# A change to a kernel

A Trainium2 kernel in raw Bass for eight cores. Each change is traced through the code before it is run; then its result is given, and at the end why.

## The inputs

From the reference program:

~~~python
D_MODEL = 2048
BATCH = 1
SEQ = 256
DEPTH = 1
HEAD_DIM = 128
MIX_WIDTH = D_MODEL
DIFF_WIDTH = MIX_WIDTH // 4
DIL_WIDTH = MIX_WIDTH - DIFF_WIDTH
N_DIL_HEADS = DIL_WIDTH // HEAD_DIM
DIL_CONFIGS = ((128, 1), (512, 4), (2048, 16))
DIL_BLOCK = 64
DIFF_QK_DIM = 64
DIFF_V_DIM = 2 * DIFF_QK_DIM
N_DIFF_HEADS = DIFF_WIDTH // DIFF_V_DIM
DIFF_QK_WIDTH = N_DIFF_HEADS * 2 * DIFF_QK_DIM
IN_WIDTH = 3 * DIL_WIDTH + 2 * DIFF_QK_WIDTH + DIFF_WIDTH
Q_BLOCK = 128
ROPE_THETA = 500000.0
ROPE_FRACTION = 4
PEER_HEADS = 8
PEER_N_KEYS = 128
PEER_N_EXPERTS = PEER_N_KEYS * PEER_N_KEYS
PEER_KEY_DIM = 256
PEER_TOPK = 16
PEER_TOKEN_BLOCK = 64
LN_EPS = 1e-5
NEG_BIG = -1e30
DEEPNORM_ALPHA = (2.0 * DEPTH) ** 0.25
DEEPNORM_BETA = (8.0 * DEPTH) ** -0.25
kernel_name = "hybrid_dilated_diffattn_peer_encoder_layer"
_drawn_inputs = setup_inputs
def setup_inputs(seed: int = 0) -> dict:
    key = jax.random.key(seed)
    ks = jax.random.split(key, 20)
    f32 = jnp.float32
    def nrm(k, shape, scale):
        return jax.random.normal(k, shape, f32) * scale
    col_scale = jnp.concatenate([
        jnp.ones((2 * DIL_WIDTH,), f32), jnp.full((DIL_WIDTH,), DEEPNORM_BETA, f32),
        jnp.ones((2 * DIFF_QK_WIDTH,), f32), jnp.full((DIFF_WIDTH,), DEEPNORM_BETA, f32)])
    return {
        "x": nrm(ks[0], (BATCH, SEQ, D_MODEL), 1.0),
        "ln_emb_g": 1.0 + nrm(ks[1], (D_MODEL,), 0.02),
        "ln_emb_b": nrm(ks[2], (D_MODEL,), 0.02),
        "w_in": nrm(ks[3], (DEPTH, D_MODEL, IN_WIDTH), D_MODEL ** -0.5) * col_scale,
        "dil_norm_g": 1.0 + nrm(ks[4], (DEPTH, HEAD_DIM), 0.02),
        "lambda_q1": nrm(ks[5], (DEPTH, DIFF_QK_DIM), 0.1),
        "lambda_k1": nrm(ks[6], (DEPTH, DIFF_QK_DIM), 0.1),
        "lambda_q2": nrm(ks[7], (DEPTH, DIFF_QK_DIM), 0.1),
        "lambda_k2": nrm(ks[8], (DEPTH, DIFF_QK_DIM), 0.1),
        "subln_g": 1.0 + nrm(ks[9], (DEPTH, DIFF_V_DIM), 0.02),
        "w_out": nrm(ks[10], (DEPTH, MIX_WIDTH, D_MODEL), MIX_WIDTH ** -0.5 * DEEPNORM_BETA),
        "ln1_g": 1.0 + nrm(ks[11], (DEPTH, D_MODEL), 0.02),
        "ln1_b": nrm(ks[12], (DEPTH, D_MODEL), 0.02),
        "peer_w_query": nrm(ks[13], (DEPTH, D_MODEL, PEER_HEADS * PEER_KEY_DIM), D_MODEL ** -0.5),
        "peer_sub_keys": nrm(ks[14], (DEPTH, PEER_HEADS, 2, PEER_N_KEYS, PEER_KEY_DIM // 2), (PEER_KEY_DIM // 2) ** -0.5),
        "peer_u": nrm(ks[15], (DEPTH, PEER_N_EXPERTS, D_MODEL), D_MODEL ** -0.5),
        "peer_v": nrm(ks[16], (DEPTH, PEER_N_EXPERTS, D_MODEL), DEEPNORM_BETA),
        "ln2_g": 1.0 + nrm(ks[17], (DEPTH, D_MODEL), 0.02),
        "ln2_b": nrm(ks[18], (DEPTH, D_MODEL), 0.02),
    }
def setup_inputs(seed=0):
    import zlib
    import numpy as np
    out = dict(_drawn_inputs(seed))
    spreads = {}
    factors = {'lambda_q1': 8.0, 'subln_g': 3.18, 'ln2_g': 2.822, 'ln2_b': 2.841}
    for name, (base, spread) in spreads.items():
        noise = np.random.default_rng([zlib.crc32(name.encode()), seed]).standard_normal(out[name].shape)
        drawn = base * np.exp(spread * noise) if base else spread * noise
        out[name] = __import__('jax').numpy.asarray(drawn.astype(out[name].dtype))
    for name, factor in factors.items():
        out[name] = (out[name] * factor).astype(out[name].dtype)
    return out
~~~

## The kernel

This version passes the check below. Parts that the changes do not touch are left out, as marked.

~~~python
import math
import numpy as np
import concourse.bass as bass
from concourse import mybir
from concourse.alu_op_type import AluOpType as ALU
F32 = mybir.dt.float32
F32R = mybir.dt.float32r
U32 = mybir.dt.uint32
ACT = mybir.ActivationFunctionType
AX_X = mybir.AxisListType.X
CORES = 8
P = 128
D = 2048
S = 256
OWN = S // CORES
T = S // P
KT = D // P
N = P // OWN
W = D // N
PER = W // P
DH = 128
DIL_HEADS = 12
DIFF_HEADS = 4
HEADS = DIL_HEADS + DIFF_HEADS
GROUPS = HEADS // N
DIFF_DQ = 64
ROPE_THETA = 500000.0
HALF_DIL = DH // 4 // 2
HALF_DIFF = DIFF_DQ // 4 // 2
ROPE_W = 2 * HALF_DIL + 2 * HALF_DIFF
ROT = 2 * HALF_DIL
REST = DH - ROT
MAP_ROT, MAP_REST = ROT // 2, REST // 2
HEADS_ROT = PER * ROT
DIL_CONFIGS = ((128, 1), (512, 4), (2048, 16))
PEER_HEADS = 8
N_KEYS = 128
TOPK = 16
UNITS = PEER_HEADS // N
PICKS = UNITS * TOPK
LN_EPS = 1e-5
ALPHA = 2.0 ** 0.25
LAM_INIT = 0.8 - 0.6 * math.exp(-0.0)
LOWEST = -3.0e38
assert MAP_ROT == 2 * HALF_DIFF and HEADS_ROT == P and DIFF_HEADS == N and GROUPS == PER
TILES = KT
ROT_TILES = D * HEADS * ROT // (P * D)
PAIR = 2
PAIRS = PER // PAIR
QUERY_TILES = TILES // PAIRS
BLOCK = 32
BLOCKS = REST // BLOCK
KEY_TILES = N * BLOCKS * BLOCK // P
BATCHES = GROUPS + 1
Q0 = ROT_TILES
QUERIES_PER_ROT = QUERY_TILES // ROT_TILES
FRONT = ROT_TILES + QUERY_TILES
GROUP = QUERY_TILES + PAIR * KEY_TILES
V0 = Q0 + PAIRS * GROUP
O0, E0 = V0 + TILES, V0 + 2 * TILES
HI_BUFS = 4
Z_BUFS = 4
Z_AHEAD = 3
SLOTS = 12
C_ID = 0
C_SAME = C_ID + P
C_MASK = C_SAME + P
C_ROPE = C_MASK + S
C_ROPEQ = C_ROPE + T * ROPE_W
C_IOTA = C_ROPEQ + ROPE_W
C_CHUNK = C_IOTA + TOPK
C_CHUNKT = C_CHUNK + N
C_END = C_CHUNKT + P
def row_group(n, block):
    return block + (block >= n)
def rot_tile(i):
    return i * (1 + QUERIES_PER_ROT)
def tile_of(n, r):
    return n - (n > r)
def core_order(core):
    return (np.arange(S) + OWN * core) % S
def shape_constants(core):
    c = np.zeros((P, C_END), np.float32)
    part = np.arange(P)
    pos = core_order(core)
    c[:, C_ID:C_ID + P] = np.eye(P, dtype=np.float32)
    c[:, C_SAME:C_SAME + P] = part[:, None] % OWN == part[None, :] % OWN
    q, k = pos[:OWN, None], pos[None, :]
    count = np.zeros((OWN, S), np.int64)
    for window, dilation in DIL_CONFIGS:
        near = np.abs(q // dilation - k // dilation) <= window // (2 * dilation)
        count += near & (q % dilation == k % dilation)
    log_count = np.where(count > 0, np.log(np.maximum(count, 1)), -1e30)
    c[:, C_MASK:C_MASK + S] = np.tile(log_count, (N, 1))
    rope = []
    for half in (HALF_DIL, HALF_DIFF):
        exponent = np.arange(0, 2 * half, 2, dtype=np.float32) / np.float32(2 * half)
        inv = np.float32(1.0) / np.power(np.float32(ROPE_THETA), exponent)
        angle = pos.astype(np.float32)[:, None] * inv[None, :]
        rope += [np.cos(angle), np.sin(angle)]
    rope = np.concatenate(rope, axis=1).astype(np.float32)
    c[:, C_ROPE:C_ROPEQ] = rope.reshape(T, P, ROPE_W).transpose(1, 0, 2).reshape(P, T * ROPE_W)
    c[:, C_ROPEQ:C_IOTA] = np.tile(rope[:OWN], (N, 1))
    c[:, C_IOTA:C_CHUNK] = np.arange(TOPK)
    c[part, C_CHUNK + part // OWN] = 1.0
    c[part // OWN, C_CHUNKT + part] = 1.0
    return c
class Chain:
    def __init__(self, eng, sem):
        self.eng, self.sem, self.n = eng, sem, 0
    def step(self, ins):
        ins.then_inc(self.sem, 1)
        self.n += 1
        return self.n
    def done(self, ins):
        self.eng.wait_ge(self.sem, self.step(ins))
def encoder_layer(nc, x, emb_gb, constants, w_k_rot, w_k, w_q, w_v, w_out, w_query, head_gain, lambdas, ln_gains,
                  keys_t, peer_u, peer_v, out):
    KB = 1024
    at = [16512]
    def take(name, shape, dt=F32):
        size = 4 * int(np.prod(shape[1:]))
        t = nc.alloc_sbuf_tensor_at(name, shape, dt, offset=at[0])
        at[0] += size + -size % 32
        return t
    def over(name, shape, offset, dt=F32):
        return nc.alloc_sbuf_tensor_at(name, shape, dt, offset=offset)
    cst = take("cst", [P, C_END])
    gain_h = take("gain_h", [P, 2, DH])
    lams = take("lams", [P, 8])
    q_rest = take("q_rest", [P, PAIR + 1, DH])
    q_turned = take("q_turned", [P, PAIR, ROT])
    q_rot = take("q_rot", [P, PAIR + 1, N, ROT])
    qT_rest = take("qT_rest", [P, PAIR + 1, P])
    qT_rot = take("qT_rot", [P, PAIR + 1, P])
    mhalf = take("mhalf", [P, 4])
    meanvar = take("meanvar", [P, T, 2])
    rstd = take("rstd", [P, T, 2])
    q_rope_tmp = take("q_rope_tmp", [P, 2, PAIR * HALF_DIL])
    root_in = take("root_in", [P, 1])
    root = take("root", [P, 4])
    neg_max = take("neg_max", [P, BATCHES])
    den = take("den", [P, BATCHES])
    rden = take("rden", [P, BATCHES])
    sumsq = take("sumsq", [P, PER])
    rms = take("rms", [P, 2, PER])
    at[0] += -at[0] % 64
    h = take("h", [P, T, D])
    HT = at[0]
    hT = take("hT", [P, KT, 2, S], F32R)
    QW = at[0]
    qw = take("qw", [P, D])
    qwT_even = take("qwT_even", [P, 2, KT, P], F32R)
    STAGE = at[0]
    qwT_odd = take("qwT_odd", [P, 2, KT, P], F32R)
    SMALL = at[0]
    kT = take("kT", [P, GROUPS, S])
    probs = take("probs", [P, BATCHES, S])
    own_hT = take("own_hT", [P, KT, OWN])
    at[0] += -at[0] % 64
    RING = at[0]
    ring = [take(f"ring{i}", [P, D]) for i in range(SLOTS)]
    ring_lo = [over(f"ring_lo{i}", [P, D], RING + 4 * D * rot_tile(i), F32R) for i in range(ROT_TILES)]
    assert at[0] <= 224 * KB, at[0]
    mixed = over("mixed", [P, PER, DH], SMALL)
    square = over("square", [P, PER, DH], SMALL + 2 * KB)
    mixT = over("mixT", [P, PER, P], SMALL + 4 * KB)
    h1 = over("h1", [P, W], SMALL + 6 * KB)
    h1T = over("h1T", [P, PER, P], SMALL + 8 * KB)
    query = over("query", [P, PER, P], SMALL)
    queryT = over("queryT", [P, PER, P], SMALL + 2 * KB)
    key_s = over("key_s", [P, UNITS, 2, N_KEYS], SMALL + 4 * KB)
    final = over("final", [P, W], SMALL)
    emb_b = over("emb_b", [P, D], STAGE)
    k_rows = over("k_rows", [P, T, HEADS * ROT], STAGE)
    probsT_parts = over("probsT_parts", [P, 2, T, GROUPS * P], STAGE + 4 * KB, F32R)
    x_rep = over("x_rep", [P, D], STAGE)
    emb_rows = [over(f"emb_row{i}", [1, D], place) for i, place in enumerate((QW + 16 * KB, STAGE + 8 * KB))]
    w_hi = over("w_hi", [P, HI_BUFS, HEADS * ROT], QW + 8 * KB, F32R)
    lamv = over("lamv", [P, 4, DIFF_DQ], SMALL + 4 * KB)
    one_row = over("one_row", [1, P], SMALL + 5 * KB)
    emb_stats = over("emb_stats", [P, T, 4, 6], SMALL + 5 * KB + 512)
    k_rope_tmp = over("k_rope_tmp", [P, 2, 2, T * DIL_HEADS * HALF_DIL], QW)
    z_h = over("z_h", [P, Z_BUFS, 2, T, P], QW, F32R)
    zT = over("zT", [P, KT, PER * P], HT)
    gain_rows = over("gain_rows", [N, 4, W], QW + 8 * KB)
    gains = over("gains", [P, 4, W], QW + 16 * KB)
    PICK, KEYS = HT - 16 * KB, HT - 8 * KB
    at[0] = PICK
    top_v = take("top_v", [P, UNITS, 2, TOPK])
    top_i = take("top_i", [P, UNITS, 2, TOPK], U32)
    top_if = take("top_if", [P, UNITS, 2, TOPK])
    cand = take("cand", [P, UNITS, TOPK, TOPK])
    pick_v = take("pick_v", [P, UNITS, TOPK])
    pick_pos = take("pick_pos", [P, UNITS, TOPK], U32)
    pick_ij = take("pick_ij", [P, UNITS, 2, TOPK], U32)
    pick_ijf = take("pick_ijf", [P, UNITS, 2, TOPK])
    pick_eq = take("pick_eq", [P, 2, TOPK, TOPK])
    pick_n = take("pick_n", [P, UNITS, 2, TOPK])
    pick_id = take("pick_id", [P, UNITS, TOPK])
    pick_row = take("pick_row", [P, PICKS], U32)
    gate_e = take("gate_e", [P, PICKS])
    gate_s = take("gate_s", [P, 2, UNITS])
    gate = take("gate", [P, PICKS])
    pre = take("pre", [P, PICKS])
    acts = take("acts", [P, PICKS])
    coef = take("coef", [P, PICKS])
    wide_spread = take("wide_spread", [P, N, 6])
    wide_stats = take("wide_stats", [P, 6])
    assert at[0] <= KEYS
    keysT = over("keysT", [P, 2 * PEER_HEADS, N_KEYS], KEYS)
    spread_coef = over("spread_coef", [P, PICKS, OWN], KEYS)
    FREE_SLOTS = (QW + 16 * KB - HT) // (4 * D)
    ROW_SLOTS = FREE_SLOTS + SLOTS
    ALL_TILES = E0 + TILES
    LAST_TILES = ALL_TILES - SLOTS
    rows = [over(f"rows{i}", [P, D], HT + i * 4 * D if i < FREE_SLOTS else
                 RING + (LAST_TILES + i - FREE_SLOTS) % SLOTS * 4 * D) for i in range(ROW_SLOTS)]
    bank = [nc.alloc_psum_tensor(f"bank{b}", [P, W], F32) for b in range(8)]
    ident = cst[:, C_ID:C_ID + P]
    same = cst[:, C_SAME:C_SAME + P]
    chunkT = cst[0:N, C_CHUNKT:C_CHUNKT + P]
    def f(ap):
        return ap.bitcast(F32)
    sem = nc.alloc_semaphore
    x_in = [sem(f"x_in{t}") for t in range(T)]
    emb_in = [sem("emb_g_in"), sem("emb_b_in")]
    const_in, gain_h_in, lam_in, gain_rows_in, keys_in = (sem(n) for n in (
        "const_in", "gain_h_in", "lam_in", "gain_rows_in", "keys_in"))
    w_in = [sem(f"w_in{s}") for s in range(SLOTS)]
    w_used = sem("w_used")
    fills, map_zeros = sem("fills"), sem("map_zeros")
    emb_g_spread, emb_b_spread, emb_b_out = sem("emb_g_spread"), sem("emb_b_spread"), sem("emb_b_out")
    emb_var, emb_root, emb_normed = sem("emb_var"), sem("emb_root"), sem("emb_normed")
    h_turned, h_hi, h_lo = sem("h_turned"), sem("h_hi"), sem("h_lo")
    wk_hi, wk_lo, k_used = sem("wk_hi"), sem("wk_lo"), sem("k_used")
    k_out_act, k_out_dve, k_roped, k_turned, k_copied = (sem("k_" + n) for n in (
        "out_act", "out_dve", "roped", "turned", "copied"))
    lam_sums, lam_exps = sem("lam_sums"), sem("lam_exps")
    q_out_act, q_out_dve, q_roped, q_rest_turned, q_rest_copied, q_rot_turned, q_rot_copied = (sem("q_" + n) for n in (
        "out_act", "out_dve", "roped", "rest_turned", "rest_copied", "rot_turned", "rot_copied"))
    qw_stepped, qw_done, qw_act, qw_dve = (sem("qw_" + n) for n in ("stepped", "done", "out_act", "out_dve"))
    qw_turned, qwT_hi, qwT_lo = sem("qw_turned"), sem("qwT_hi"), sem("qwT_lo")
    scored, maxed, exped, weighed, p_turned = (sem("att_" + n) for n in (
        "scored", "maxed", "exped", "weighed", "turned"))
    pT_hi, pT_lo, zh_hi, zh_lo = sem("att_hi"), sem("att_lo"), sem("z_h_hi"), sem("z_h_lo")
    z_done, z_act, z_dve = sem("z_done"), sem("z_copied_act"), sem("z_copied_dve")
    o_done = sem("o_done")
    o_squares, o_eps, o_root, o_normed, o_turned, o_copied = (sem("o_" + n) for n in (
        "squares", "eps", "root", "normed", "turned", "copied"))
    gain_spread, gain_out = sem("gain_spread"), sem("gain_out")
    residual = sem("residual")
    wide_st, wide_sum, wide_var, wide_root = (sem("wide_" + n) for n in ("stats", "sums", "var", "root"))
    h1_done, h1_turned, h1_copied = sem("h1_done"), sem("h1_turned"), sem("h1_copied")
    e_out, e_turned, e_copied, ks_done, ks_out = (sem("query_" + n) for n in (
        "out", "turned", "copied", "scored", "scores_out"))
    x_spread, x_out = sem("x_spread"), sem("x_out")
    pick_shift, pick_exp, pick_ready = sem("pick_shift"), sem("pick_exp"), sem("pick_ready")
    row_in = [sem(f"row_in{s}") for s in range(ROW_SLOTS)]
    dotted, gelued, coef_ready, row_used = sem("dotted"), sem("gelued"), sem("coef_ready"), sem("row_used")
    final_done, stored = sem("final_done"), sem("stored")
    def load(eng, tile):
        if tile < FRONT:
            i, j = divmod(tile, 1 + QUERIES_PER_ROT)
            source = w_k_rot[i] if j == 0 else w_q[i * QUERIES_PER_ROT + j - 1]
        elif tile < V0:
            pair, j = divmod(tile - Q0, GROUP)
            source = w_q[pair * QUERY_TILES + j] if j < QUERY_TILES else w_k[pair * PAIR * KEY_TILES + j - QUERY_TILES]
        else:
            source = next(array[tile - first] for array, first in (
                (w_query, E0), (w_out, O0), (w_v, V0)) if tile >= first)
        return eng.dma_start(slot(tile)[:], source).then_inc(w_in[tile % SLOTS], 16)
    def slot(tile):
        return ring[tile % SLOTS]
    def wait_tile(eng, tile):
        eng.wait_ge(w_in[tile % SLOTS], 16 * (tile // SLOTS + 1))
    def wait_used(eng, tile):
        i, j = divmod(tile, 1 + QUERIES_PER_ROT)
        if tile < FRONT and j == 0:
            eng.wait_ge(k_used, (i + 1) * (KT // ROT_TILES))
        elif tile < FRONT:
            eng.wait_ge(w_used, i * QUERIES_PER_ROT + j)
        else:
            eng.wait_ge(w_used, tile - ROT_TILES + 1)
    def rot_weights(kt):
        i, part = divmod(kt, KT // ROT_TILES)
        return ring[rot_tile(i)][:, part * HEADS * ROT:(part + 1) * HEADS * ROT]
    def rot_weights_low(kt):
        i, part = divmod(kt, KT // ROT_TILES)
        return ring_lo[i][:, part * HEADS * ROT:(part + 1) * HEADS * ROT]
    def wait_row(eng, g):
        eng.wait_ge(row_in[g % ROW_SLOTS], 16 * (g // ROW_SLOTS + 1))
    G_BANKS, B_BANKS = (4, 5, 4, 5), (0, 1, 0, 1)
    GAIN_AFTER = {0: 2, 2: 3}
    H_BANKS = (6, 7)
    K_BANKS, KT_BANKS = (2, 3), (4, 7)
    Q_BANKS = (1, 7)
    QW_BANKS = (0, 1, 2, 3)
    TURN_BANKS = (5, 6)
    SCORE_BANK = 4
    P_BANKS = (0, 1)
    def turn_bank(j):
        return bank[H_BANKS[j % 2]][:]
    def query_tile(pair, kt):
        j = kt // (KT // QUERY_TILES)
        if pair == 0:
            return rot_tile(j // QUERIES_PER_ROT) + 1 + j % QUERIES_PER_ROT
        return Q0 + pair * GROUP + j
    def group_of(b):
        return max(b - 1, 0)
    def pair_of(b):
        return group_of(b) // PAIR
    def place_of(b):
        return b if b <= PAIR else b - PAIR - 1
    def key_tile(b, t):
        pair, j = divmod(group_of(b), PAIR)
        return Q0 + pair * GROUP + QUERY_TILES + j * KEY_TILES + t
    def wait_weighted(eng, b):
        if b == 0:
            eng.wait_ge(qw_done, 1)
        else:
            wait_used(eng, key_tile(b, KEY_TILES - 1))
    def blocks_of(b):
        return {0: (0, 1), 1: (1, 2)}.get(b, (0, 1, 2))
    def places(pair):
        return range(PAIR + 1) if pair == 0 else range(PAIR)
    def rest_turn_bank(pair):
        return bank[TURN_BANKS[0]][:, 0:(PAIR + 1) * P] if pair == 0 else bank[Q_BANKS[1]][:, PAIR * P:2 * PAIR * P]
    def rot_turn_bank(pair):
        return bank[TURN_BANKS[1]][:, 0:(PAIR + 1) * P] if pair == 0 else bank[Q_BANKS[1]][:, 0:PAIR * P]
    def score_bank(b):
        return bank[Q_BANKS[1] if b == BATCHES - 1 else SCORE_BANK][:, 0:S]
    def qwT(b):
        return qwT_odd if b % 2 else qwT_even
    def wide_turn_bank(b, c):
        return bank[TURN_BANKS[(b * N + c) % 2]][:]
    def qwT_part(b, c, part):
        return (qwT(b)[:, part, c * PER:(c + 1) * PER, :],
                wide_turn_bank(b, c).rearrange("p (k q) -> p k q", k=PER))
    ALL, FIRST, LAST = slice(0, GROUPS * P), slice(0, (GROUPS - 1) * P), slice((GROUPS - 1) * P, GROUPS * P)
    def h_tile(d):
        return h[:, :, d * P:(d + 1) * P]
    def z_bank(d):
        return bank[(2, 3, 5, 4)[d % 4]]
    O_BANKS = (0, 1, 6, 7)
    X_BANKS = (0, 2, 4, 6)
    QUERY_BANK, QUERY_T_BANK, KEY_S_BANK = (3, 4), (5, 6), (7, 1)
    DIL_SCALE, DIFF_SCALE = DH ** -0.5, DIFF_DQ ** -0.5
    def token_rows(n):
        return slice(n * OWN, (n + 1) * OWN)
    with nc.Block() as block:
        @block.sync
        def _(sp):
            x_v = x.rearrange("(t p) d -> p t d", p=P)
            for t in range(T):
                sp.dma_start(h[:, t, :], x_v[:, t, :]).then_inc(x_in[t], 16)
            for tile in range(ALL_TILES):
                if tile >= SLOTS:
                    wait_used(sp, tile - SLOTS)
                load(sp, tile)
                if tile == O0 - 1 + SLOTS:
                    sp.dma_start(keysT[:], keys_t).then_inc(keys_in, 16)
            sp.wait_ge(final_done, 1)
            sp.dma_start(out, final[:]).then_inc(stored, 16)
            sp.wait_ge(stored, 16)
        @block.gpsimd
        def _(pool):
            nc.gpsimd.memset(one_row[:], 1.0).then_inc(fills, 1)
            nc.gpsimd.memset(mhalf[:], -0.5).then_inc(fills, 1)
            pool.wait_ge(fills, 2)
            pool.wait_ge(emb_var, 1)
            nc.gpsimd.tensor_tensor(rstd[:, :, 1], rstd[:, :, 0], mhalf[:, 0:T], ALU.pow).then_inc(emb_root, 1)
            for zeros in (q_rest, q_rot):
                nc.gpsimd.memset(zeros[:], 0.0).then_inc(map_zeros, 1)
            pool.wait_ge(o_eps, 1)
            nc.gpsimd.tensor_tensor(rms[:, 1, :], rms[:, 0, :], mhalf[:, 0:PER], ALU.pow).then_inc(o_root, 1)
            pool.wait_ge(wide_var, 1)
            nc.gpsimd.tensor_tensor(rstd[:, 0, 1:2], rstd[:, 0, 0:1], mhalf[:, 0:1], ALU.pow).then_inc(wide_root, 1)
            for g in range(2 * PICKS):
                k = g % PICKS
                if g < PICKS and k % TOPK == 0:
                    pool.wait_ge(pick_ready, k // TOPK + 1)
                last = g - ROW_SLOTS
                if FREE_SLOTS <= g < ROW_SLOTS:
                    wait_used(pool, LAST_TILES + g - FREE_SLOTS)
                if 0 <= last < PICKS:
                    pool.wait_ge(dotted, last + 1)
                elif last >= PICKS:
                    pool.wait_ge(row_used, last - PICKS + 1)
                nc.gpsimd.indirect_dma_start(
                    rows[g % ROW_SLOTS][:], None, peer_u if g < PICKS else peer_v,
                    bass.IndirectOffsetOnAxis(pick_row[:, k:k + 1], 0)).then_inc(row_in[g % ROW_SLOTS], 16)
        @block.scalar
        def _(act):
            for i, row in enumerate(emb_rows):
                act.dma_start(row[:], emb_gb[:, i]).then_inc(emb_in[i], 16)
            act.dma_start(cst[:], constants).then_inc(const_in, 16)
            act.dma_start(gain_h[:], head_gain).then_inc(gain_h_in, 16)
            act.dma_start(lamv[:], lambdas.partition_broadcast(P)).then_inc(lam_in, 16)
            def bias_out(q):
                act.wait_ge(emb_b_spread, q + 1)
                nc.scalar.copy(emb_b[:, q * 512:(q + 1) * 512], bank[B_BANKS[q]][:]).then_inc(emb_b_out, 1)
            def weight_hi(kt):
                wait_tile(act, rot_tile(kt // (KT // ROT_TILES)))
                if kt >= HI_BUFS:
                    act.wait_ge(k_used, kt - HI_BUFS + 1)
                nc.scalar.copy(w_hi[:, kt % HI_BUFS, :], rot_weights(kt)).then_inc(wk_hi, 1)
            bias_out(0)
            bias_out(1)
            weight_hi(0)
            bias_out(2)
            weight_hi(1)
            bias_out(3)
            for j in range(KT // 2):
                act.wait_ge(h_turned, j + 1)
                turned = turn_bank(j).rearrange("p (k s) -> p k s", k=2)
                nc.scalar.copy(own_hT[:, 2 * j:2 * j + 2, :], turned[:, :, 0:OWN])
                nc.scalar.copy(hT[:, 2 * j:2 * j + 2, 0, :], turned).then_inc(h_hi, 1)
                if j + 1 < KT // 2:
                    weight_hi(2 * j + 2)
                    weight_hi(2 * j + 3)
            def queries_out(pair):
                wait_used(act, query_tile(pair, KT - 1))
                r, queries_of = slice(0, P // 2), bank[Q_BANKS[pair]]
                if pair == 0:
                    for to, first, last, scale in ((q_rest[r, 0, 0:80], 0, 80, DIFF_SCALE),
                                                   (q_rest[r, 1, 80:DH], 80, DH, DIFF_SCALE),
                                                   (q_rest[r, PAIR, :], DH, 2 * DH, DIL_SCALE)):
                        nc.scalar.activation(to, queries_of[r, first:last], ACT.Copy, scale=scale).then_inc(q_out_act, 1)
                else:
                    nc.scalar.activation(q_rest[r, 0:PAIR, :], queries_of[r, 0:PAIR * DH].rearrange(
                        "p (j e) -> p j e", j=PAIR), ACT.Copy, scale=DIL_SCALE).then_inc(q_out_act, 1)
                for n in (0, 1):
                    nc.scalar.copy(q_turned[token_rows(n), :, :], queries_of[token_rows(n), 0:PAIR * DH].rearrange(
                        "p (j e) -> p j e", j=PAIR)[:, :, n * ROT:(n + 1) * ROT]).then_inc(q_out_act, 1)
            def queries_copied(pair):
                act.wait_ge(q_rest_turned, pair + 1)
                nc.scalar.copy(qT_rest[:, 0:len(places(pair)), :], rest_turn_bank(pair).rearrange("p (b q) -> p b q", q=P)
                               ).then_inc(q_rest_copied, 1)
            def rotated_queries_copied(pair):
                act.wait_ge(q_rot_turned, pair + 1)
                nc.scalar.copy(qT_rot[:, 0:len(places(pair)), :], rot_turn_bank(pair).rearrange("p (b q) -> p b q", q=P)
                               ).then_inc(q_rot_copied, 1)
            def qw_out(b):
                wait_weighted(act, b)
                act.wait_ge(qw_turned, b * N)
                for c in range(0, N, 2):
                    nc.scalar.copy(qw[:, c * W:(c + 1) * W], bank[QW_BANKS[c]][:]).then_inc(qw_act, 1)
            def qwT_high(b):
                for c in range(N):
                    act.wait_ge(qw_turned, b * N + c + 1)
                    to, turned = qwT_part(b, c, 0)
                    nc.scalar.copy(to, turned).then_inc(qwT_hi, 1)
            def exponentials(b):
                act.wait_ge(maxed, b + 1)
                nc.scalar.activation(probs[:, b, :], probs[:, b, :], ACT.Exp, bias=neg_max[:, b:b + 1], scale=-1.0,
                                     accum_out=den[:, b:b + 1]).then_inc(exped, 1)
# ... lines 458 to 483 left out
            def h_high(d):
                if d < Z_BUFS:
                    act.wait_ge(qw_turned, BATCHES * N)
                else:
                    act.wait_ge(z_done, d - Z_BUFS + 1)
                nc.scalar.copy(z_h[:, d % Z_BUFS, 0], h_tile(d)).then_inc(zh_hi, 1)
            def probs_high(part, columns):
                act.wait_ge(p_turned, part + 1)
                for k in range(T):
                    nc.scalar.copy(probsT_parts[:, 0, k, columns], bank[P_BANKS[k]][:, columns]).then_inc(pT_hi, 1)
# ... lines 494 to 543 left out
        def _(dve):
# ... lines 545 to 568 left out
            def rotation(x1, x2, cos, sin, tmp1, tmp2, last=None):
                def sines():
                    step_of(nc.vector.tensor_tensor(tmp1, x1, sin, ALU.mult))
                    done(nc.vector.tensor_tensor(tmp2, x2, sin, ALU.mult))
                def cosines():
                    step_of(nc.vector.tensor_tensor(x1, x1, cos, ALU.mult))
                    done(nc.vector.tensor_tensor(x2, x2, cos, ALU.mult))
                def sums():
                    step_of(nc.vector.tensor_tensor(x1, x1, tmp2, ALU.subtract))
                    ins = nc.vector.tensor_tensor(x2, x2, tmp1, ALU.add)
                    if last is None:
                        step_of(ins)
                    else:
                        ins.then_inc(last, 1)
                return [sines, cosines, sums]
            def key_rotation(first, heads, width, half, tab, tmp):
                v = k_rows[:, :, first:first + heads * width].rearrange("p t (a w) -> p t a w", w=width)
                tabs = cst[:, C_ROPE:C_ROPEQ].rearrange("p (t w) -> p t w", t=T)
                shape = [P, T, heads, half]
                cos, sin = (tabs[:, :, tab + c * half:tab + (c + 1) * half].unsqueeze(2).broadcast_to(shape)
                            for c in range(2))
                tmps = [tmp[:, c, 0:T * heads * half].rearrange("p (t a w) -> p t a w", t=T, a=heads)
                        for c in range(2)]
                return rotation(v[:, :, :, 0:half], v[:, :, :, half:2 * half], cos, sin, *tmps, k_roped)
            def turned_lo(j):
                dve.wait_ge(h_hi, j + 1)
                nc.vector.tensor_tensor(hT[:, 2 * j:2 * j + 2, 1, :], turn_bank(j).rearrange("p (k s) -> p k s", k=2),
                                        f(hT[:, 2 * j:2 * j + 2, 0, :]), ALU.subtract).then_inc(h_lo, 1)
            def weight_lo(kt):
                dve.wait_ge(wk_hi, kt + 1)
                nc.vector.tensor_tensor(rot_weights_low(kt), rot_weights(kt), f(w_hi[:, kt % HI_BUFS, :]),
                                        ALU.subtract).then_inc(wk_lo, 1)
# ... lines 601 to 611 left out
            def queries_out(pair):
# ... lines 613 to 617 left out
                if pair == 0:
                    for to, first, last, scale in ((q_rest[r, 0, 0:48], 0, 48, DIFF_SCALE),
                                                   (q_rest[r, 1, 48:DH], 48, DH, DIFF_SCALE),
                                                   (q_rest[r, PAIR, :], DH, 2 * DH, DIL_SCALE)):
                        nc.vector.tensor_scalar(to, queries_of[r, first:last], scale, None, ALU.mult).then_inc(q_out_dve, 1)
                else:
                    nc.vector.tensor_scalar(q_rest[r, 0:PAIR, :], queries_of[r, 0:PAIR * DH].rearrange(
                        "p (j e) -> p j e", j=PAIR), DIL_SCALE, None, ALU.mult).then_inc(q_out_dve, 1)
            def query_rotation(pair):
                def stages(first, last, count, half, tab):
                    v = q_turned[:, first:last, :].rearrange("p j (a w) -> p j a w", a=count)
                    shape = [P, last - first, count, half]
                    cos, sin = (cst[:, C_ROPEQ + tab + k * half:C_ROPEQ + tab + (k + 1) * half].unsqueeze(1).unsqueeze(1)
                                .broadcast_to(shape) for k in range(2))
                    tmp = [q_rope_tmp[:, k, first * HALF_DIL:last * HALF_DIL].rearrange(
                        "p (j a w) -> p j a w", j=last - first, a=count) for k in range(2)]
                    return rotation(v[..., 0:half], v[..., half:2 * half], cos, sin, *tmp)
                def spread(place, j, first, last, scale):
                    shape = [P, N, last - first]
                    nc.vector.scalar_tensor_tensor(
                        q_rot[:, place, :, first:last], q_turned[:, j, first:last].unsqueeze(1).broadcast_to(shape), scale,
                        cst[:, C_CHUNK:C_CHUNK + N].unsqueeze(2).broadcast_to(shape), ALU.mult, ALU.mult
                        ).then_inc(q_roped, 1)
# ... lines 641 to 657 left out
            def qw_out(b):
                wait_weighted(dve, b)
                dve.wait_ge(qw_turned, b * N)
                for c in range(1, N, 2):
                    nc.vector.tensor_copy(qw[:, c * W:(c + 1) * W], bank[QW_BANKS[c]][:]).then_inc(qw_dve, 1)
            def qwT_low(b):
                for c in range(N):
                    dve.wait_ge(qwT_hi, b * N + c + 1)
                    high, turned = qwT_part(b, c, 0)
                    nc.vector.tensor_tensor(qwT_part(b, c, 1)[0], turned, f(high), ALU.subtract).then_inc(qwT_lo, 1)
            def maxima(b):
                dve.wait_ge(scored, b + 1)
                if group_of(b) > 0:
                    nc.vector.tensor_tensor_reduce(probs[:, b, :], score_bank(b), cst[:, C_MASK:C_MASK + S], -1.0, -LOWEST,
                                                   ALU.add, ALU.min, neg_max[:, b:b + 1]).then_inc(maxed, 1)
                else:
                    done(nc.vector.tensor_scalar(probs[:, b, :], score_bank(b), -1.0, None, ALU.mult))
                    nc.vector.tensor_reduce(neg_max[:, b:b + 1], probs[:, b, :], AX_X, ALU.min).then_inc(maxed, 1)
# ... lines 676 to 686 left out
            def lambda_sums():
                dve.wait_ge(lam_in, 16)
                for m in range(2):
                    done(nc.vector.tensor_tensor(lamv[:, 2 * m, :], lamv[:, 2 * m, :], lamv[:, 2 * m + 1, :], ALU.mult))
                    nc.vector.tensor_reduce(lams[:, m:m + 1], lamv[:, 2 * m, :], AX_X, ALU.add).then_inc(lam_sums, 1)
                dve.wait_ge(gain_h_in, 16)
                step_of(nc.vector.tensor_scalar(gain_h[:, 1, :], gain_h[:, 1, :], 1.0 - LAM_INIT, None, ALU.mult))
            def lambda_difference():
                dve.wait_ge(lam_exps, 1)
                done(nc.vector.tensor_tensor(lams[:, 4:5], lams[:, 3:4], lams[:, 2:3], ALU.subtract))
                done(nc.vector.tensor_scalar(lams[:, 5:6], lams[:, 4:5], LAM_INIT, None, ALU.subtract))
# ... lines 698 to 733 left out
            def h_low(d):
                dve.wait_ge(zh_hi, d + 1)
                nc.vector.tensor_tensor(z_h[:, d % Z_BUFS, 1], h_tile(d), f(z_h[:, d % Z_BUFS, 0]), ALU.subtract
                                        ).then_inc(zh_lo, 1)
            def probs_low(part, columns):
                for k in range(T):
                    dve.wait_ge(pT_hi, T * part + k + 1)
                    nc.vector.tensor_tensor(probsT_parts[:, 1, k, columns], bank[P_BANKS[k]][:, columns],
                                            f(probsT_parts[:, 0, k, columns]), ALU.subtract).then_inc(pT_lo, 1)
# ... lines 743 to 758 left out
            for i, b in enumerate(O_BANKS):
                nc.vector.scalar_tensor_tensor(mixed[:, i, :], bank[b][:, 0:DH], rms[:, 1, i:i + 1],
                                               gain_h[:, 1 if i == 0 else 0, :], ALU.mult, ALU.mult).then_inc(o_normed, 1)
            def wide_norm(which, source, buf, sums, marks):
                done(nc.vector.bn_stats(wide_stats[:], source[:]))
                nc.vector.tensor_tensor(wide_spread[:], wide_stats[:].unsqueeze(1).broadcast_to([P, N, 6]),
                                        cst[:, C_CHUNK:C_CHUNK + N].unsqueeze(2).broadcast_to([P, N, 6]), ALU.mult
# ... lines 766 to 769 left out
                if which == 0:
                    dve.wait_ge(gain_out, 4)
                done(nc.vector.scalar_tensor_tensor(buf[:], source[:], meanvar[:, 0, 0:1], gains[:, 2 * which, :],
                                                    ALU.subtract, ALU.mult))
                dve.wait_ge(wide_root, which + 1)
# ... lines 775 to 781 left out
                nc.vector.scalar_tensor_tensor(buf[:], buf[:], rstd[:, 0, 1:2], gains[:, 2 * which + 1, :],
                                               ALU.mult, ALU.add).then_inc(marks, 1)
            wait_used(dve, O0 + KT - 1)
            wide_norm(0, bank[1], h1, bank[0][:, 0:N * 6], h1_done)
            for u in range(UNITS):
# ... lines 787 to 833 left out
            def coefficients(u):
                k = slice(u * TOPK, (u + 1) * TOPK)
                dve.wait_ge(gelued, u + 1)
                done(nc.vector.tensor_tensor(coef[:, k], acts[:, k], gate[:, k], ALU.mult))
                shape = [P, TOPK, OWN]
                nc.vector.tensor_tensor(spread_coef[:, k, :], same[:, 0:OWN].unsqueeze(1).broadcast_to(shape),
                                        coef[:, k].unsqueeze(2).broadcast_to(shape), ALU.mult).then_inc(coef_ready, 1)
# ... lines 841 to 853 left out
        def _(pe):
            def tiles_of_32(out_bank, stationary, tile, start, stop):
                for n in range(N):
                    ins = nc.tensor.matmul(out_bank[n * OWN:(n + 1) * OWN, :], stationary,
                                           tile[:, n * W:(n + 1) * W], start=start, stop=stop)
                return ins
            def turn_wide(out_bank, src):
                for i in range(PER):
                    ins = nc.tensor.transpose(out_bank[:, i * P:(i + 1) * P], src[:, i * P:(i + 1) * P], ident)
                return ins
            pe.wait_ge(fills, 1)
            def spread_row(part, q, in_bank, mark):
                pe.wait_ge(emb_in[part], 16)
                nc.tensor.matmul(bank[in_bank][:], one_row[:], emb_rows[part][:, q * 512:(q + 1) * 512],
                                 start=True, stop=True).then_inc(mark, 1)
            def spread_gain(q):
                spread_row(0, q, G_BANKS[q], emb_g_spread)
            def spread_bias(q):
                if q >= 2:
                    pe.wait_ge(emb_b_out, q - 1)
                spread_row(1, q, B_BANKS[q], emb_b_spread)
# ... lines 875 to 922 left out
            def turn_queries(pair):
                pe.wait_ge(q_out_act, 5 if pair == 0 else 8)
                pe.wait_ge(q_out_dve, 5 if pair == 0 else 8)
                for j in places(pair):
                    ins = nc.tensor.transpose(rest_turn_bank(pair)[:, j * P:(j + 1) * P], q_rest[:, j, :], ident)
                ins.then_inc(q_rest_turned, 1)
            def turn_rotated_queries(pair):
                pe.wait_ge(q_roped, PAIR + 1 if pair == 0 else 2 * PAIR + 1)
                for j in places(pair):
                    ins = nc.tensor.transpose(rot_turn_bank(pair)[:, j * P:(j + 1) * P],
                                              q_rot[:, j].rearrange("p n w -> p (n w)"), ident)
                ins.then_inc(q_rot_turned, 1)
            turn_queries(0)
            def turn_keys():
                pe.wait_ge(k_roped, 2)
                for n in range(N):
                    for t in range(T):
                        c = n % 2 * S + t * P
                        ins = nc.tensor.transpose(bank[KT_BANKS[n // 2]][:, c:c + P],
                                                  k_rows[:, t, n * HEADS_ROT:(n + 1) * HEADS_ROT], ident)
                    if n % 2 == 1:
                        ins.then_inc(k_turned, 1)
            def weights_of_queries(b):
# ... lines 946 to 955 left out
                for step in range(N):
                    if step > 0:
                        pe.wait_ge(qw_stepped, b * (N - 1) + step)
                    for r in range(N):
                        rows_r, c = slice(r * BLOCK, (r + 1) * BLOCK), (r - step) % N
                        for n in range(N):
                            if r not in [row_group(n, block) for block in blocks_of(b)]:
                                continue
                            first = left[n, c] == len(blocks_of(b))
                            left[n, c] -= 1
                            ins = nc.tensor.matmul(
                                bank[QW_BANKS[c]][n * OWN:(n + 1) * OWN, :],
                                qT_rest[rows_r, place_of(b), n * OWN:(n + 1) * OWN],
                                slot(key_tile(b, tile_of(n, r)))[rows_r, c * W:(c + 1) * W],
                                start=first, stop=left[n, c] == 0)
                    if step < N - 1:
                        ins.then_inc(qw_stepped, 1)
# ... lines 973 to 976 left out
            def turn_weights(b, c):
                pe.wait_ge(qw_dve if c % 2 else qw_act, b * N // 2 + c // 2 + 1)
                if b * N + c >= 2:
                    pe.wait_ge(qwT_lo, b * N + c - 1)
                elif c == 1:
                    pe.wait_ge(q_rot_copied, 1)
                turn_wide(wide_turn_bank(b, c), qw[:, c * W:(c + 1) * W]).then_inc(qw_turned, 1)
            def scores(b, between=None, first=0, last=KT):
                if b == 0:
                    pe.wait_ge(k_copied, 2)
                if first == 0 and 1 <= b < BATCHES - 1:
                    pe.wait_ge(maxed, b)
                for kt in range(first, last):
                    if kt % PER == 0:
                        pe.wait_ge(qwT_lo, b * N + kt // PER + 1)
# ... lines 992 to 1003 left out
            def turn_probs(g):
                pe.wait_ge(weighed, g + 2)
                for k in range(T):
                    ins = nc.tensor.transpose(bank[P_BANKS[k]][:, g * P:(g + 1) * P], probs[:, g + 1, k * P:(k + 1) * P],
                                              ident)
                return ins
            def turn_first_probs(kt):
                if kt == KT // 2:
                    for g in range(GROUPS - 1):
                        ins = turn_probs(g)
                    ins.then_inc(p_turned, 1)
# ... lines 1015 to 1030 left out
            weights_of_queries(4)
            scores(3, lambda kt: turn_weights(4, kt // 2 - N) if kt % 2 else None, first=KT // 2)
            scores(4, turn_first_probs)
            def weigh_tokens(d, columns):
# ... lines 1035 to 1049 left out
            def whole_z(d):
                if d >= 4:
                    pe.wait_ge(z_act if d % 2 == 0 else z_dve, d // 2 - 1)
                weigh_tokens(d, LAST if d < Z_AHEAD else ALL).then_inc(z_done, 1)
            def values(kt):
                wait_tile(pe, V0 + kt)
                pe.wait_ge(z_act if kt % 2 == 0 else z_dve, kt // 2 + 1)
                for i, b in enumerate(O_BANKS):
                    for n in range(N):
                        c = (i * N + n) * DH
                        ins = nc.tensor.matmul(bank[b][n * OWN:(n + 1) * OWN, 0:DH],
                                               zT[:, kt, i * P + n * OWN:i * P + (n + 1) * OWN],
                                               slot(V0 + kt)[:, c:c + DH], start=(kt == 0), stop=(kt == KT - 1))
                    if kt == KT - 1:
                        ins.then_inc(o_done, 1)
                if kt < KT - 1:
                    ins.then_inc(w_used, 1)
            BEHIND = 1
# ... lines 1068 to 1072 left out
            def spread_gains(which):
                for j in which:
                    nc.tensor.matmul(bank[2 + j][:], chunkT, gain_rows[:, j, :], start=True, stop=True
                                     ).then_inc(gain_spread, 1)
# ... lines 1077 to 1081 left out
                pe.wait_ge(o_normed, i + 1)
                ins = nc.tensor.transpose(bank[0][:, i * P:(i + 1) * P], mixed[:, i, :], ident)
                if i == 0:
                    ins.then_inc(w_used, 1)
            ins.then_inc(o_turned, 1)
            spread_gains((2,))
            pe.wait_ge(residual, 1)
            for n in range(N):
                nc.tensor.matmul(bank[1][n * OWN:(n + 1) * OWN, :], ident[0:OWN, 0:OWN],
                                 h[0:OWN, 0, n * W:(n + 1) * W], start=True, stop=False)
            spread_gains((3,))
            pe.wait_ge(o_copied, 1)
            for kt in range(KT):
                i, n = divmod(kt, N)
                wait_tile(pe, O0 + kt)
                tiles_of_32(bank[1], mixT[:, i, n * OWN:(n + 1) * OWN], slot(O0 + kt), False, kt == KT - 1
                            ).then_inc(w_used, 1)
            def sum_stats(which, out_ap):
                pe.wait_ge(wide_st, which + 1)
                nc.tensor.matmul(out_ap, same, wide_spread[:].rearrange("p n s -> p (n s)"), start=True, stop=True
                                 ).then_inc(wide_sum, 1)
            sum_stats(0, bank[0][:, 0:N * 6])
            pe.wait_ge(h1_done, 1)
            pe.wait_ge(gain_out, 4)
            turn_wide(bank[2], h1).then_inc(h1_turned, 1)
            def spread_tokens(parts):
                for n in parts:
                    r = slice(n * OWN, (n + 1) * OWN)
                    nc.tensor.matmul(bank[X_BANKS[n]][:], same[r, :], h1[r, :], start=True, stop=True).then_inc(x_spread, 1)
            pe.wait_ge(h1_copied, 1)
            for u in range(UNITS):
                for kt in range(KT):
                    n_of, i = divmod(kt, PER)
                    tile = E0 + (u * KT + kt) // 2
                    if kt % 2 == 0:
                        wait_tile(pe, tile)
                    if u == 1 and kt == 0:
                        pe.wait_ge(x_out, N)
                    for n in range(N):
                        c = (kt % 2 * N + n) * 2 * P
                        ins = nc.tensor.matmul(bank[QUERY_BANK[u]][n * OWN:(n + 1) * OWN, 0:2 * P],
                                               h1T[:, i, n_of * OWN:(n_of + 1) * OWN], slot(tile)[:, c:c + 2 * P],
                                               start=(kt == 0), stop=(kt == KT - 1))
                    if kt % 2 == 1:
                        ins.then_inc(w_used, 1)
                if u == 0:
                    pe.wait_ge(h1_copied, 1)
                    spread_tokens((0, 1))
                pe.wait_ge(e_out, u + 1)
                for c in range(2):
                    ins = nc.tensor.transpose(bank[QUERY_T_BANK[u]][:, c * P:(c + 1) * P], query[:, 2 * u + c, :], ident)
                ins.then_inc(e_turned, 1)
                if u == 0:
                    spread_tokens((2, 3))
                    pe.wait_ge(keys_in, 16)
                pe.wait_ge(e_copied, u + 1)
                for c in range(2):
                    for n in range(N):
                        ins = nc.tensor.matmul(
                            bank[KEY_S_BANK[u]][n * OWN:(n + 1) * OWN, c * N_KEYS:(c + 1) * N_KEYS],
                            queryT[:, 2 * u + c, n * OWN:(n + 1) * OWN], keysT[:, (n * UNITS + u) * 2 + c, :],
                            start=True, stop=True)
                ins.then_inc(ks_done, 1)
            pe.wait_ge(residual, 2)
            nc.tensor.matmul(bank[2][:], ident, final[:], start=True, stop=False)
            for k in range(PICKS):
                wait_row(pe, PICKS + k)
                if k % TOPK == 0:
                    pe.wait_ge(coef_ready, k // TOPK + 1)
                tiles_of_32(bank[2], spread_coef[:, k, :], rows[(PICKS + k) % ROW_SLOTS], False, k == PICKS - 1
                            ).then_inc(row_used, 1)
            sum_stats(1, bank[3][:, 0:N * 6])
def kernel(x, ln_emb_g, ln_emb_b, w_in, dil_norm_g, lambda_q1, lambda_k1, lambda_q2, lambda_k2, subln_g, w_out,
           ln1_g, ln1_b, peer_w_query, peer_sub_keys, peer_u, peer_v, ln2_g, ln2_b):
    import concourse.bacc as _bacc
    from concourse.bass_utils import run_bass_kernel_spmd as _run
    a = np.ascontiguousarray
    dil, diff = DIL_HEADS * DH, DIFF_HEADS * DH
    qa, ka, va, qd, kd, vd = np.split(np.asarray(w_in)[0], np.cumsum([dil, dil, dil, diff, diff]), axis=1)
    def tiles(m):
        return a(np.asarray(m).reshape(TILES, P, D))
    def by_rotation(dil_part, diff_part):
        dil_part = dil_part.reshape(D, DIL_HEADS, DH)
        diff_part = diff_part.reshape(D, DIFF_HEADS, 2, DIFF_DQ)
        rot = np.concatenate([diff_part[..., :MAP_ROT].reshape(D, DIFF_HEADS, ROT), dil_part[:, :, :ROT]], axis=1)
        rest = np.concatenate([diff_part[..., MAP_ROT:].reshape(D, DIFF_HEADS, REST), dil_part[:, :, ROT:]], axis=1)
        return rot.reshape(D, GROUPS, N, ROT), rest.reshape(D, GROUPS, N, BLOCKS, BLOCK)
    q_rot, q_rest = by_rotation(qa, qd)
    k_rot, k_rest = by_rotation(ka, kd)
    q_all = np.empty((D, GROUPS, N, N, BLOCK), np.float32)
    w_k = np.empty((GROUPS, KEY_TILES, N, BLOCK, D), np.float32)
    for n in range(N):
        q_all[:, :, n, n] = q_rot[:, :, n]
        for block in range(BLOCKS):
            r = row_group(n, block)
            q_all[:, :, n, r] = q_rest[:, :, n, block]
            w_k[:, tile_of(n, r), r] = k_rest[:, :, n, block].transpose(1, 2, 0)
    shared = {
        "emb_gb": a(np.stack([ln_emb_g, ln_emb_b])[None]),
        "w_k_rot": a(k_rot.reshape(ROT_TILES, KT // ROT_TILES, P, HEADS * ROT).transpose(0, 2, 1, 3)
                     .reshape(ROT_TILES, P, D)),
        "w_k": a(w_k.reshape(GROUPS * KEY_TILES, P, D)),
        "w_q": a(q_all.reshape(QUERY_TILES, KT // QUERY_TILES, P, PAIRS, PAIR, N, DH)
                 .transpose(3, 0, 2, 1, 5, 4, 6).reshape(TILES, P, D)),
        "w_v": tiles(np.concatenate([vd, va], axis=1)),
        "w_out": tiles(np.concatenate([np.asarray(w_out)[0][dil:], np.asarray(w_out)[0][:dil]], axis=0)),
        "w_query": tiles(np.asarray(peer_w_query)[0].reshape(KT // 2, 2, P, N, UNITS, 2 * P)
                         .transpose(4, 0, 2, 1, 3, 5)),
        "head_gain": a(np.repeat(np.stack([np.asarray(dil_norm_g)[0], np.asarray(subln_g)[0]])[None], P, axis=0)),
        "lambdas": a(np.concatenate([lambda_q1, lambda_k1, lambda_q2, lambda_k2])),
        "ln_gains": a(np.stack([np.asarray(v)[0].reshape(N, W) for v in (ln1_g, ln1_b, ln2_g, ln2_b)], axis=1)),
        "keys_t": a(np.asarray(peer_sub_keys)[0].transpose(3, 0, 1, 2).reshape(P, 2 * PEER_HEADS, N_KEYS)),
        "peer_u": a(np.asarray(peer_u)[0]),
        "peer_v": a(np.asarray(peer_v)[0]),
    }
    tokens = np.asarray(x)[0]
    in_maps = [{"x": a(tokens[core_order(c)]), "constants": shape_constants(c), **shared} for c in range(CORES)]
    nc = _bacc.Bacc("TRN2", target_bir_lowering=False, num_devices=1)
    order = ["x", "emb_gb", "constants", "w_k_rot", "w_k", "w_q", "w_v", "w_out", "w_query", "head_gain", "lambdas", "ln_gains",
             "keys_t", "peer_u", "peer_v"]
    args = [nc.dram_tensor(n, in_maps[0][n].shape, F32, kind="ExternalInput").ap() for n in order]
    args.append(nc.dram_tensor("wide_out", (P, W), F32, kind="ExternalOutput").ap())
    encoder_layer(nc, *args)
    r = _run(nc, in_maps, core_ids=list(range(CORES)))
    wide = [r.results[c]["wide_out"].reshape(N, OWN, W).transpose(1, 0, 2).reshape(OWN, D) for c in range(CORES)]
    return np.concatenate(wide, axis=0)[None]
~~~

## The check

Each version is built for the chip and then run in the instruction-level simulator with its race detector on. The run must end, and the outputs must be finite and agree with the reference within bounds. A version can fail by a data race, a semaphore race, a deadlock, NaN or inf, wrong values, a read of memory that it has not written, or a refusal by the build. The simulator fills memory that was never written with NaN and refuses most reads of bytes that still belong to an earlier tile.

## Change 1, to the kernel above

~~~diff
--- before.py
+++ after.py
@@ -160,6 +160,7 @@
     at[0] += -at[0] % 64
     RING = at[0]
     ring = [take(f"ring{i}", [P, D]) for i in range(SLOTS)]
+    ring_pair = [over(f"ring_pair{i}", [P, 2 * D], RING + 8 * D * i) for i in range(SLOTS // 2)]
     ring_lo = [over(f"ring_lo{i}", [P, D], RING + 4 * D * rot_tile(i), F32R) for i in range(ROT_TILES)]
     assert at[0] <= 224 * KB, at[0]
     mixed = over("mixed", [P, PER, DH], SMALL)
@@ -228,6 +229,7 @@
     const_in, gain_h_in, lam_in, gain_rows_in, keys_in = (sem(n) for n in (
         "const_in", "gain_h_in", "lam_in", "gain_rows_in", "keys_in"))
     w_in = [sem(f"w_in{s}") for s in range(SLOTS)]
+    pair_in = [sem(f"pair_in{s}") for s in range(0, SLOTS, 2)]
     w_used = sem("w_used")
     fills, map_zeros = sem("fills"), sem("map_zeros")
     emb_g_spread, emb_b_spread, emb_b_out = sem("emb_g_spread"), sem("emb_b_spread"), sem("emb_b_out")
@@ -267,13 +269,18 @@
             pair, j = divmod(tile - Q0, GROUP)
             source = w_q[pair * QUERY_TILES + j] if j < QUERY_TILES else w_k[pair * PAIR * KEY_TILES + j - QUERY_TILES]
         else:
-            source = next(array[tile - first] for array, first in (
+            place, (array, first) = tile % SLOTS // 2, next((array, first) for array, first in (
                 (w_query, E0), (w_out, O0), (w_v, V0)) if tile >= first)
+            return eng.dma_start(ring_pair[place][:], array[(tile - first) // 2].rearrange("p a d -> p (a d)")).then_inc(pair_in[place], 16)
         return eng.dma_start(slot(tile)[:], source).then_inc(w_in[tile % SLOTS], 16)
     def slot(tile):
         return ring[tile % SLOTS]
     def wait_tile(eng, tile):
-        eng.wait_ge(w_in[tile % SLOTS], 16 * (tile // SLOTS + 1))
+        if tile >= V0:
+            earlier = (V0 - 1 - tile // 2 * 2 % SLOTS) // SLOTS + 1
+            eng.wait_ge(pair_in[tile % SLOTS // 2], 16 * (tile // SLOTS + 1 - earlier))
+        else:
+            eng.wait_ge(w_in[tile % SLOTS], 16 * (tile // SLOTS + 1))
     def wait_used(eng, tile):
         i, j = divmod(tile, 1 + QUERIES_PER_ROT)
         if tile < FRONT and j == 0:
@@ -354,11 +361,11 @@
             x_v = x.rearrange("(t p) d -> p t d", p=P)
             for t in range(T):
                 sp.dma_start(h[:, t, :], x_v[:, t, :]).then_inc(x_in[t], 16)
-            for tile in range(ALL_TILES):
+            for tile in (*range(V0), *range(V0, ALL_TILES, 2)):
                 if tile >= SLOTS:
-                    wait_used(sp, tile - SLOTS)
+                    wait_used(sp, tile - SLOTS if tile < V0 else tile + 1 - SLOTS)
                 load(sp, tile)
-                if tile == O0 - 1 + SLOTS:
+                if tile == O0 + SLOTS:
                     sp.dma_start(keysT[:], keys_t).then_inc(keys_in, 16)
             sp.wait_ge(final_done, 1)
             sp.dma_start(out, final[:]).then_inc(stored, 16)
@@ -1159,7 +1166,7 @@
     dil, diff = DIL_HEADS * DH, DIFF_HEADS * DH
     qa, ka, va, qd, kd, vd = np.split(np.asarray(w_in)[0], np.cumsum([dil, dil, dil, diff, diff]), axis=1)
     def tiles(m):
-        return a(np.asarray(m).reshape(TILES, P, D))
+        return a(np.asarray(m).reshape(TILES // 2, 2, P, D).transpose(0, 2, 1, 3))
     def by_rotation(dil_part, diff_part):
         dil_part = dil_part.reshape(D, DIL_HEADS, DH)
         diff_part = diff_part.reshape(D, DIFF_HEADS, 2, DIFF_DQ)
@@ -1186,7 +1193,7 @@
         "w_v": tiles(np.concatenate([vd, va], axis=1)),
         "w_out": tiles(np.concatenate([np.asarray(w_out)[0][dil:], np.asarray(w_out)[0][:dil]], axis=0)),
         "w_query": tiles(np.asarray(peer_w_query)[0].reshape(KT // 2, 2, P, N, UNITS, 2 * P)
-                         .transpose(4, 0, 2, 1, 3, 5)),
+                         .transpose(4, 0, 2, 1, 3, 5).reshape(TILES, P, D)),
         "head_gain": a(np.repeat(np.stack([np.asarray(dil_norm_g)[0], np.asarray(subln_g)[0]])[None], P, axis=0)),
         "lambdas": a(np.concatenate([lambda_q1, lambda_k1, lambda_q2, lambda_k2])),
         "ln_gains": a(np.stack([np.asarray(v)[0].reshape(N, W) for v in (ln1_g, ln1_b, ln2_g, ln2_b)], axis=1)),
~~~

### Trace

1. Hunks in order.
- `ring_pair`: six [P, 2*D] views at RING + 8*D*i.
- `pair_in`: six new semaphores, for places 0 to 5.
- `load`: tiles from V0 on go as one two-tile DMA into `ring_pair[place]`, incrementing `pair_in[place]` by 16.
- `wait_tile`: a new threshold for tiles from V0 on.
- SP loop: steps of 2 from V0, with a wait on `tile + 1 - SLOTS`; the `keysT` trigger moves from tile 59 to 60.
- Host `tiles`: gives [8, P, 2, D]; `w_query` gets an explicit reshape first.

2. Constants. PER = 4, TILES = 16, ROT_TILES = 16*32/128 = 4, QUERY_TILES = 8, KEY_TILES = 4*3*32/128 = 3, Q0 = 4, FRONT = 12 and GROUP = 8 + 6 = 14. Hence V0 = 4 + 28 = 32, O0 = 48, E0 = 64, ALL_TILES = 80 and SLOTS = 12. All three array starts are even and SLOTS is even, so no pair crosses an array boundary or the ring's wrap.

3. Addresses. `ring` slots are 4*2048 = 8192 bytes, already a multiple of 32, so slot s is at RING + 8192*s. `ring_pair[i]` starts at RING + 16384*i, which is slot 2i, and covers slots 2i and 2i+1. Tile 32: slot 8, place 4, slots 8 and 9. Tile 34: place 5. Tile 36: place 0. Tile 78: 78 % 12 = 6, place 3. The last view ends where slot 11 ends, so no space is added. PE still reads through `slot(tile)`, the same bytes.

4. Is the source laid out for this? `reshape(TILES // 2, 2, P, D).transpose(0, 2, 1, 3)` puts row (2i+a)*128+p at [i, p, a]. `array[(tile - first) // 2]` is [P, 2, D], and `p a d -> p (a d)` merges two adjacent contiguous dims into 4096 elements. Half a = 0 lands in the even slot and a = 1 in the odd slot. For tile 50, index 1 gives tiles 2 and 3 of `w_out`, wanted in slots 2 and 3. This matches. The DRAM tensors take their shapes from `in_maps`, so they are declared 4-D as well.

5. `w_query`: the transpose gives (2, 8, P, 2, N, 2P), and the last three dims hold 2*4*256 = 2048 elements. `reshape(TILES, P, D)` is the former tile array, and `tiles` then pairs it. Tile E0 + 8 is index 4, a = 0, the first of u = 1. The `w_q`, `w_k` and `w_k_rot` arrays do not go through `tiles`, and their load branches still assign `source` as before.

6. Is the new DMA legal? It goes DRAM to SBUF in F32 on both sides from SP, with the 128 partitions in dim 0. The Trainium skill's DMA page takes k from the slowest non-unit dim: 128 on both sides gives 16 engines, 8 rows each, far below the 65,535-descriptor limit. The increment is 16. Closed.

7. Thresholds of `wait_tile`. `tile // 2 * 2 % SLOTS` is the even slot e, and `earlier` = (31 - e)//12 + 1 counts the single loads of that slot.
- Slot 8: (23)//12 + 1 = 2 (tiles 8, 20). Tile 32: 16*(2+1-2) = 16.
- Tile 33: same e and 33//12 = 2, giving 16.
- Slot 10: 21//12 + 1 = 2; tile 34 gives 16.
- Slot 0: 31//12 + 1 = 3 (0, 12, 24); tile 36 gives 16*(4-3) = 16.
- Tile 44, slot 8: 16*(4-2) = 32, the second pair fill.
- Slot 6: 25//12 + 1 = 3; tiles 78 and 79 give 16*(7-3) = 64, for fills 42, 54, 66 and 78.
Tiles below V0 keep the old count on `w_in`, and those semaphores receive no later increments.

8. Can two pair DMAs fill one count, as the DMA page warns for transfers sharing a semaphore? The fill for 44 and 45 is issued after `wait_used(sp, 33)`. PE uses 33 only after `wait_tile(pe, 33)`, which needs `pair_in[4]` at 16 in full. So the first fill has landed and both of its waits have passed before the next increments begin. The same chain holds for the last trip: 78 waits on 67, and PE waited on 66 and 67 at 48 first. No ambiguous wait exists.

9. Are the overwritten slots free? For the pair at 32 the wait is `wait_used(sp, 21)`, `w_used` >= 18. Tile 20 needed 17. PE increments in tile order, and matmuls complete in program order per the TensorE page, so 18 covers tile 20 too. Since tile + 1 - 12 is at least 21, which is not below FRONT, the branch with `k_used` is not involved. Old single fills of slots 8 and 9 (tiles 20, 21) had to land before PE used them. The `queries` loop is partly left out, but this relies on the same shared counter that the single waits used.

10. Does waiting one tile later close a cycle? The tightest case is the pair 58, 59, which now waits on tile 47 (`w_used` >= 44). That increment comes after all `values`, on the transpose of `mixed` i = 0, which waits for `o_normed`. That wait depends on DVE, and through `o_eps` on Pool; neither needs tile 58. `w_out` tiles are used only after it. The pair 46, 47 waits on 35, used by `values(3)`, which needs only tile 35. The pair 32, 33 waits on 21, before any value tile is needed. No cycle.

11. `keysT`. Old trigger: after tile 59, behind tile 47's use. New: tile 60 exists in the step-2 range, behind `wait_used(sp, 49)`, `w_used` >= 46. KEYS = HT - 8 KB is `h[:, 1, :]`, and the later residual matmuls read `h[0:OWN, 0, ...]` only. The DMA is issued later than before, so its target is at least as free. PE waits `keys_in` after the u = 0 query matmuls, tiles 64 to 71, and SP reaches those without `keys_in`. An odd trigger would have been skipped; 60 is met exactly once.

12. Expert rows over the ring. FREE_SLOTS = (32 + 16) KB / 8 KB = 6, LAST_TILES = 68. Row g = 6 goes to slot 8 after `wait_used(pool, 68)`. The pair DMA for 68, 69 writes slots 8 and 9 together, but tile 68's use follows the full count, so both halves have landed. g = 16 uses slot 6 after tile 78, with the same argument for slot 7. No pair write follows on those slots.

13. Semaphores: the declared ones come to about 120, and six more make about 126, under the 256 on the core, of which some are reserved. The `final_done` and `stored` path is unchanged. `place, (array, first) = ..., next(...)` unpacks as intended.

14. The riskiest access is the two-slot write over tiles still in use, and `wait_used(sp, ... tile + 1 - SLOTS)` closes it; the threshold formula agrees with the fill counts at both ends. No fault was found in any hunk, and the forecast is that the version gives the right outputs.

Verdict before the run: it passes the check (chance of passing: 93 in 100).

### Result

The version read memory that it had not written, or went out of bounds.

~~~text
RuntimeError: Attempt to read data for sbuf tensor ring8_84 (id: 41) accessed memory that's potentially conflicting with
  - ring_pair4_92 (line 127, 
~~~

## Trying a fix

The message, cut after "line 127,", refuses a read made through `ring8_84` because those bytes conflict with `ring_pair4_92`. Tile 32, the first from V0, has slot 32 % 12 = 8 and place 8 // 2 = 4. The changed `load` fills it through `ring_pair[place]`, but `slot(tile)` still returns `ring[tile % SLOTS]`. After `wait_tile(pe, V0 + kt)`, `values(0)` therefore reads through `ring8` what was last written through `ring_pair4`. Step 3 took the same addresses to be enough; the simulator also asks which tensor the bytes belong to. A repair must read each pair-loaded tile through its pair tensor: even tile first half, odd tile second. Doing this in `slot` also mends the same slip for the `w_out` and `w_query` reads, and leaves tiles below V0 on `ring`.

~~~diff
--- before.py
+++ after.py
@@ -275,4 +275,7 @@
         return eng.dma_start(slot(tile)[:], source).then_inc(w_in[tile % SLOTS], 16)
     def slot(tile):
+        if tile >= V0:
+            half = tile % 2 * D
+            return ring_pair[tile % SLOTS // 2][:, half:half + D]
         return ring[tile % SLOTS]
     def wait_tile(eng, tile):
~~~

Writer and reader of every tile from V0 on now name one tensor, with unchanged addresses, counts and space. Slicing an already sliced view is done elsewhere, as in `rest_turn_bank(pair)[:, ...]`. The main risk is `rows10`, which takes the first half of `ring_pair0` after tile 72 while tile 73 may still be read from the second half. That holds only if the simulator judges ownership by bytes. A left-out read bypassing `slot` is a smaller risk. Chance of passing: 84 in 100.

The patched version passed the check.

The run confirms that with `slot` naming the pair view, nothing more is refused. The addresses, waits and instructions are those of the refused version, so the patch quiets the check while the program does the same; neither was run on a chip. No order or overlap is given up, and the two-tile loads stay. The forecast's `rows10` case drew no refusal, which alone does not prove that ownership is judged by bytes.

## Why change 1 failed

The deciding rule comes from the stated check and the message: in most reads, bytes have to be read under the name that last wrote them. Before the change, the value, output and query tiles were loaded through `slot(tile)[:]` and read through `slot(tile)`, one name. By the printed addresses and waits, a chip would read the right bytes even without the patch; only the checker objects.

The trace in hindsight. Step 3 is right about the addresses but left out the deciding point. It wrote "PE still reads through `slot(tile)`, the same bytes" and went no further. The stated check "refuses most reads of bytes that still belong to an earlier tile", so the name of the last writer had to be followed to each reader as well.

Step 14 then ranked the two-slot overwrite as the riskiest access, although the new name was riskier, and its forecast that the version gives the right outputs was false: the check refused the read. Step 7's counts recompute correctly: tile 32 waits for 16, tile 44 for 32, tile 78 for 64. Step 12's arithmetic also holds: `rows` writes and reads its slots under its own name. The patched version passed with those thresholds and waits untouched.

To carry over. When a change adds a separately allocated tensor over a buffer and moves the writer to it, list every reader and check that each names the same tensor, because this simulator tracks who owns the bytes by tensor name as well as by address.
